# A change to a kernel

A Trainium2 kernel in raw Bass for eight cores. Each change is traced through the code before it is run; then its result is given, and at the end why.

## The inputs

From the reference program:

~~~python
D_MODEL = 1024
BATCH = 16
SEQ = 2048
DEPTH = 1
N_MOD = 9
D_FF = 2816
EPS = 1e-6
ATT_GROUPS = ((128, 1), (512, 4), (2048, 16))
ATT_HEADS_PER_GROUP = 4
ATT_HEADS = ATT_HEADS_PER_GROUP * len(ATT_GROUPS)
ATT_HEAD_DIM = 64
ATT_WIDTH = ATT_HEADS * ATT_HEAD_DIM
ATT_OUT_WIDTH = ATT_HEADS_PER_GROUP * ATT_HEAD_DIM
ALIBI_MAX = 8.0
GLA_HEADS = 4
GLA_KEY_DIM = D_MODEL // 2
GLA_VAL_DIM = D_MODEL
GLA_DK = GLA_KEY_DIM // GLA_HEADS
GLA_DV = GLA_VAL_DIM // GLA_HEADS
GLA_GATE_RANK = 16
GLA_TAU = 16.0
GLA_CHUNK = 64
IN_SPLITS = (ATT_WIDTH, ATT_WIDTH, ATT_WIDTH, GLA_KEY_DIM, GLA_KEY_DIM, GLA_VAL_DIM, GLA_VAL_DIM, GLA_GATE_RANK, D_MODEL, D_MODEL)
IN_WIDTH = sum(IN_SPLITS)
kernel_name = 'hybrid_dilated_attn_gla_macaron_adaln'
def setup_inputs(seed: int = 0) -> dict:
    key = jax.random.key(seed)
    ks = jax.random.split(key, 22)
    f32 = jnp.float32
    def nrm(k, shape, fan_in, scale=1.0):
        return jax.random.normal(k, shape, f32) * (scale * fan_in ** -0.5)
    def gain(k, shape):
        return 1.0 + 0.05 * jax.random.normal(k, shape, f32)
    return {
        'x': jax.random.normal(ks[0], (BATCH, SEQ, D_MODEL), f32),
        'c': jax.random.normal(ks[1], (BATCH, D_MODEL), f32),
        'w_mod': nrm(ks[2], (DEPTH, D_MODEL, N_MOD * D_MODEL), D_MODEL, 0.2),
        'b_mod': 0.01 * jax.random.normal(ks[3], (DEPTH, N_MOD * D_MODEL), f32),
        'g_ffn1': gain(ks[4], (DEPTH, D_MODEL)),
        'ffn1_w1': nrm(ks[5], (DEPTH, D_MODEL, D_FF), D_MODEL),
        'ffn1_w3': nrm(ks[6], (DEPTH, D_MODEL, D_FF), D_MODEL),
        'ffn1_w2': nrm(ks[7], (DEPTH, D_FF, D_MODEL), D_FF),
        'g_mix': gain(ks[8], (DEPTH, D_MODEL)),
        'w_in': nrm(ks[9], (DEPTH, D_MODEL, IN_WIDTH), D_MODEL),
        'q_norm_g': gain(ks[10], (DEPTH, ATT_HEAD_DIM)),
        'k_norm_g': gain(ks[11], (DEPTH, ATT_HEAD_DIM)),
        'gla_gate_up': nrm(ks[12], (DEPTH, GLA_GATE_RANK, GLA_KEY_DIM), GLA_GATE_RANK),
        'gla_gate_bias': 0.1 * jax.random.normal(ks[13], (DEPTH, GLA_KEY_DIM), f32),
        'gla_out_norm_g': gain(ks[14], (DEPTH, GLA_DV)),
        'w_branch_att': nrm(ks[15], (DEPTH, ATT_OUT_WIDTH, D_MODEL), ATT_OUT_WIDTH),
        'w_branch_gla': nrm(ks[16], (DEPTH, GLA_VAL_DIM, D_MODEL), GLA_VAL_DIM),
        'w_out': nrm(ks[17], (DEPTH, D_MODEL, D_MODEL), D_MODEL),
        'g_ffn2': gain(ks[18], (DEPTH, D_MODEL)),
        'ffn2_w1': nrm(ks[19], (DEPTH, D_MODEL, D_FF), D_MODEL),
        'ffn2_w3': nrm(ks[20], (DEPTH, D_MODEL, D_FF), D_MODEL),
        'ffn2_w2': nrm(ks[21], (DEPTH, D_FF, D_MODEL), D_FF),
    }
~~~

## The kernel

This version passes the check below. Parts that the changes do not touch are left out, as marked.

~~~python
import math
from contextlib import ExitStack
import numpy as np
import concourse.bass as bass
import concourse.mybir as mybir
from concourse.bass_utils import run_bass_kernel_spmd
F32 = mybir.dt.float32
BF16 = mybir.dt.bfloat16
AF = mybir.ActivationFunctionType
ALU = mybir.AluOpType
P = 128
S = 2048
D = 1024
DC = 8
NTS = 4
TS = 512
FF = 2816
FC = 22
NB = 2
EPS = 1e-6
ATT_GROUPS = ((128, 1), (512, 4), (2048, 16))
OFF_AQ, OFF_AK, OFF_AV = 0, 768, 1536
OFF_GQ, OFF_GK, OFF_GV, OFF_GR, OFF_GD, OFF_GA, OFF_GG = 2304, 2816, 3328, 4352, 5376, 5392, 6416
IN_W = 7440
SLOPES = [2.0 ** (-8.0 * (i + 1) / 12.0) for i in range(12)]
C_ID, C_STEP, C_CAUS = 0, 128, 512
# ... lines 27 to 33 stand in the diff
        self.lastw = {}
        self.readers = {}
        self.dcount = {}
        self.group_slots = set()
    def _deps(self, reads, writes):
        deps = set()
        for k in reads:
            t = self.lastw.get(k)
            if t is not None:
                deps.add(t)
        for k in writes:
            t = self.lastw.get(k)
            if t is not None:
                deps.add(t)
            deps.update(self.readers.get(k, ()))
# ... lines 49 to 55 left out
    def op(self, eng, fn, reads=(), writes=()):
        deps = self._deps(reads, writes)
        i = len(self.ops)
        self.ops.append(dict(eng=eng, fn=fn, deps=deps, dma=None, key=tuple(writes)))
        self._commit(i, reads, writes)
    def dma(self, fn, slot, reads=(), writes=(), group=False, queue="sp"):
        deps = self._deps(reads, writes)
        i = len(self.ops)
        self.dcount[slot] = self.dcount.get(slot, 0) + 1
        if group:
            self.group_slots.add(slot)
            deps = set(d for d in deps if self.ops[d]["dma"] is None or self.ops[d]["dma"][0] != slot)
        self.ops.append(dict(eng=queue, fn=fn, deps=deps, dma=(slot, self.dcount[slot]), key=tuple(writes)))
        self._commit(i, reads, writes)
    def transfer(self, old_keys, new_keys):
        toks = set()
        for k in old_keys:
            t = self.lastw.get(k)
            if t is not None:
                toks.add(t)
            toks.update(self.readers.get(k, ()))
        for k in new_keys:
            self.lastw[k] = None
            self.readers[k] = set(toks)
    @staticmethod
    def _cost(it):
        name, kw = it["fn"]
        out = kw["ap"] if name == "memset" else kw["out"]
        n = 1
        for s in out.shape[1:]:
            n *= s
        e = it["eng"]
        if it["dma"] is not None:
# ... lines 89 to 104 stand in the diff
        units = []
        unit_of = [0] * len(ops)
        lastpe = None
        for i, it in enumerate(ops):
            if it["eng"] == "pe" and lastpe is not None and ops[units[lastpe][-1]]["key"] == it["key"]:
                units[lastpe].append(i)
                unit_of[i] = lastpe
            else:
                unit_of[i] = len(units)
                units.append([i])
                if it["eng"] == "pe":
                    lastpe = unit_of[i]
        nu = len(units)
        udeps = []
        for k, u_ in enumerate(units):
# ... lines 120 to 122 left out
            d.discard(k)
            udeps.append(d)
        for k, u_ in enumerate(units):
            for d in udeps[k]:
                assert units[d][0] < u_[-1]
        eng = [ops[u_[0]]["eng"] for u_ in units]
        cost = [sum(self._cost(ops[i]) for i in u_) for u_ in units]
# ... lines 130 to 148 left out
        while left:
            best = None
            for e in self.ENG:
                q = queue[e]
                bk = None
                for pos in range(min(self.LOOK[e], len(q))):
                    k = q[pos]
                    st = free[e]
                    ok = True
                    for d in udeps[k]:
# ... lines 159 to 162 left out
                        if t > st:
                            st = t
# ... lines 165 to 172 left out
            st, e, pos, k = best
# ... lines 174 to 262 left out
def build_nc(upto=99, dbg=False, nbr=NB):
    nc = bass.Bass("TRN2", target_bir_lowering=False)
    def din(name, shape):
        return nc.dram_tensor(name, list(shape), F32, kind="ExternalInput").ap()
# ... lines 267 to 273 left out
    w_in = din("w_in", [D, IN_W])
# ... lines 275 to 287 left out
    with es:
        h = sb("h", [P, 16, D], F32)
        u = sb("u", [P, DC, S], BF16)
        arena = sb("arena", [P, 28 * 1024], BF16)
        NST = 2
        stg = [sb(f"stg{i}", [P, 2048], F32) for i in range(NST)]
        NWB = 4
# ... lines 295 to 299 left out
        t16 = [sb(f"t16_{i}", [P, TS], BF16) for i in range(NT16)]
# ... lines 301 to 309 left out
        smallT = sb("smallT", [P, 120], F32)
# ... lines 311 to 315 left out
        gsh = sb("gsh", [P, D], F32)
        rmask = sb("rmask", [P, TS], BF16)
        causM = sb("causM", [P, P], BF16)
        sc = sb("sc", [P, 2, TS], BF16)
        gdT = gsh[0:80, 0:512].bitcast(BF16)
        psum = es.enter_context(nc.psum_tensor("ps", [P, 8 * TS], F32))
# ... lines 322 to 326 left out
        bmodT = smallT[:, 0:72]
        gT = smallT[:, 72:96].rearrange("p (l n) -> p l n", l=3)
        cT = smallT[:, 96:112].rearrange("p (b n) -> p b n", b=2)
        negb = smallT[:, 112:116]
        gno = smallT[:, 116:118]
        qg = smallT[:, 118:119]
        kg = smallT[:, 119:120]
        ident = t32[2][:, 0:P]
        stepsM = cst[:, 0:384]
        KB = 512
        wbs += [arena[:, (48 + 4 * i) * KB:(52 + 4 * i) * KB] for i in range(2)]
        WX_KEYS = [("wb", NWB), ("wb", NWB + 1)]
        xt = arena[:, 24 * KB:32 * KB].bitcast(F32).rearrange("p (k d) -> p k d", k=2)
# ... lines 340 to 360 stand in the diff
        GLO_KEYS = [("g", f, t) for f in range(4) for t in range(NTS)]
        GHI_KEYS = [("g", f, t) for f in range(4, 8) for t in range(NTS)]
        GX_KEYS = [("g", f, t) for f in (6, 7) for t in range(NTS)]
        FFN_KEYS = GLO_KEYS + GHI_KEYS + W2_KEYS
# ... lines 365 to 381 stand in the diff
            cnt = dict(bank=0, t32=0, tL=0, t16=0, alt=0)
            seq = []
            def bank(hold=False):
                while cnt["bank"] % 8 in held:
                    cnt["bank"] += 1
                i = cnt["bank"] % 8
                cnt["bank"] += 1
                if hold:
                    held.add(i)
                return psum[:, i * TS:(i + 1) * TS], ("ps", i), i
# ... lines 392 to 395 left out
            def tmpL():
                i = 2 + cnt["tL"] % 2
                cnt["tL"] += 1
                return t32[i], ("t32", i)
            def tmp16():
                i = cnt["t16"] % NT16
                cnt["t16"] += 1
                return t16[i], ("t16", i)
            def alt():
                cnt["alt"] += 1
                return "act" if cnt["alt"] % 2 else "dve"
            def copy_op(eng, out, in_, reads, writes):
                if eng == "act":
                    pg.op("act", ("copy", dict(out=out, in_=in_)), reads, writes)
                else:
                    pg.op(eng, ("tensor_copy", dict(out=out, in_=in_)), reads, writes)
            def mm(out, lhsT, rhs, start, stop, reads, writes):
                pg.op("pe", ("matmul", dict(out=out, lhsT=lhsT, rhs=rhs, start=start, stop=stop)),
                      reads, writes)
            W = dict(dma=0, cast=0, stg=list(range(NST)), wb=list(range(NWB)), staged=[], ready={}, n=0, spare=1, ret=True)
# ... lines 416 to 427 left out
            def w_cast(d, st):
# ... lines 429 to 432 left out
                if isinstance(ceng, tuple):
                    a, b_ = views[0][1:]
                    mv = gsh[:, ceng[1] * b_:(ceng[1] + 1) * b_].unsqueeze(1).to_broadcast([P, a, b_])
                    wv = wbs[j][:, 0:n].rearrange("p (a b) -> p a b", a=a)
# ... lines 437 to 456 left out
            def get(src, a, b_, ceng="pool"):
                seq.append(([(src, a, b_)], ceng) if a else (src, ceng))
                k = W["n"]
                W["n"] += 1
                if order:
                    pump()
                    return W["ready"].pop(k)
                return w_cast(seq[k], w_issue(seq[k]))
            def rel(*keys):
                for k in keys:
                    if k[1] < NWB or not W["ret"]:
                        W["wb"].append(k[1])
                if order:
                    pump()
            def more_slots(old):
                pg.transfer(old, WX_KEYS)
                W["wb"] += [NWB, NWB + 1]
                W["ret"] = False
# ... lines 475 to 696 left out
            def ffn(fi, l, b, begin, ready, tail, settled=None):
# ... lines 698 to 700 left out
                def unit(w1t, w3t, fl, j, ts):
                    ensure_u(ts)
                    (w1v, w1k), (w3v, w3k) = w1t, w3t
                    sl = slice(ts * TS, (ts + 1) * TS)
# ... lines 705 to 717 left out
                for (f0, nf, last) in ((0, 8, False), (8, 8, False), (16, 6, True)):
# ... lines 719 to 728 left out
                    if f0 == 0:
                        ta = tile(0)
                        tb = None
                        for tg in ((0, 1), (2,), (3,)):
# ... lines 733 to 737 left out
                            if tb is None:
                                tb = tile(1)
# ... lines 740 to 766 left out
                    for tt in range(16):
# ... lines 768 to 782 left out
                        if last:
# ... lines 784 to 787 left out
            def weave(core, dense):
                n, m = len(core), len(dense)
                i = j = 0
                while i < n or j < m:
                    if j >= m or (i < n and i * m <= j * n):
                        core[i]()
                        i += 1
                    else:
                        dense[j]()
                        j += 1
                    tick()
            def toks(dil, r, n, cnt_=P):
                st0 = r + dil * P * n
                return slice(st0, st0 + dil * (cnt_ - 1) + 1, dil)
            def tsof(dil, n, nn=1):
                if dil == 16:
                    return list(range(NTS))
# ... lines 805 to 887 stand in the diff
                if nb == 1:
                    for r0 in range(0, dil, 4):
                        uns.append([(r0 + a, 0, 1, a * P) for a in range(4)])
                else:
# ... lines 892 to 910 stand in the diff
                        if nb == 1:
                            sv = stepsM[:, 0:P].unsqueeze(1).to_broadcast([P, 4, P])
                            pv_, tv = [z.rearrange("p (a f) -> p a f", a=4) for z in (ps_, t32[hh][:])]
                        elif w_ == 512:
                            sv = stepsM[:, 0:256].unsqueeze(1).to_broadcast([P, 2, 256])
                            pv_, tv = [z.rearrange("p (a f) -> p a f", a=2) for z in (ps_, t32[hh][:])]
                        else:
                            sv, pv_, tv = stepsM[:, 0:w_], ps_[:, 0:w_], t32[hh][:, 0:w_]
                        pg.op("dve", ("scalar_tensor_tensor", dict(out=tv, in0=sv, scalar=cs[hh], in1=pv_,
                                                                   op0=ALU.mult, op1=ALU.add)), [psk, "cst"], [("t32", hh)])
                        ei = (m % 2) * 2 + hh
                        pg.op("act", ("activation", dict(out=t16[ei][:, 0:w_], in_=t32[hh][:, 0:w_], func=AF.Exp)),
                              [("t32", hh)], [("t16", ei)])
# ... lines 924 to 942 stand in the diff
                def pv(m):
                    un = uns[m]
                    for idx, (r, n, nq, o) in enumerate(un):
# ... lines 946 to 966 stand in the diff
                        scores(m)
                units.append(lambda: step(0))
# ... lines 969 to 990 stand in the diff
                c0 = TS if ts == 3 else 0
                return gdT[gd_pb(ts):gd_pb(ts) + 16, c0:c0 + TS]
            def gd_dense():
                st_ = {}
                def one(ts):
                    if ts == 0:
                        st_["w"] = get(kc_view(w_in, OFF_GD, 16), DC, 16)
                    wv, wk = st_["w"]
                    pd, pdk, _ = bank()
                    pb_ = gd_pb(ts)
                    for kc in range(DC):
                        mm(pd[pb_:pb_ + 16, :], wv[:, kc, :], u[:, kc, ts * TS:(ts + 1) * TS], kc == 0, kc == DC - 1,
                           [wk, ("u", ts)], [pdk])
                    copy_op("act", gd_ap(ts), pd[pb_:pb_ + 16, :], [pdk], [("gd", ts)])
                    if ts == 3:
                        rel(wk)
                return [lambda ts=ts: one(ts) for ts in range(NTS)]
            GW = {}
            def gla_dense(s):
                hh, ts = s // 4, s % 4
                p = s % 2
                sl = slice(ts * TS, (ts + 1) * TS)
                et, ek = t32[2 * ((s + 1) % 2)], ("t32", 2 * ((s + 1) % 2))
                bt, bk = t32[2 * ((s + 1) % 2) + 1], ("t32", 2 * ((s + 1) % 2) + 1)
                def gates():
# ... lines 1016 to 1031 left out
                    pg.op("act", ("activation", dict(out=ebl[:, p, :], in_=bt[:, 127:512:128], func=AF.Exp,
                                                     scale=-1.0 / 16)), [bk], [("ebl", p)])
                    pg.op("act", ("activation", dict(out=bt[:], in_=bt[:], func=AF.Exp, scale=1.0 / 16)), [bk], [bk])
                def proj(i):
                    (wq, wk2), wk = GW["qk"]
                    w_ = (wq, wk2)[i]
                    pq, pqk, _ = bank()
                    for kc in range(DC):
                        mm(pq, w_[:, kc, :], u[:, kc, sl], kc == 0, kc == DC - 1, [wk, ("u", ts)], [pqk])
                    dst, dk, m_, mk = ((qd[p], ("qd", p), et, ek), (ki[p], ("ki", p), bt, bk))[i]
# ... lines 1042 to 1044 left out
                st_ = {}
                def vproj(c4):
                    wv, wk = GW["v"]
                    if c4 % 2 == 0:
                        st_["b"] = bank(True)
                    pv_, pvk, bi = st_["b"]
# ... lines 1051 to 1068 left out
            def gla_core(s):
                hh, ts = s // 4, s % 4
                p = s % 2
                sl = slice(ts * TS, (ts + 1) * TS)
                st_ = {}
                def c1():
# ... lines 1075 to 1081 left out
                    pt, ptk, bi = bank()
# ... lines 1083 to 1088 left out
                def c2():
# ... lines 1090 to 1113 left out
                def c3(c4):
# ... lines 1115 to 1117 left out
                    po, pok, bi = st_[c4 // 2]
# ... lines 1119 to 1126 left out
                    if c4 == 3:
                        pg.op("act", ("activation", dict(out=orr[:, p, :], in_=oss[:, p, :], func=AF.Ln, bias=kst[:, 0:1],
                                                         scale=1.0 / 256)), [("oss", p), "kst0"], [("orr", p)])
                        pg.op("act", ("activation", dict(out=orr[:, p, :], in_=orr[:, p, :], func=AF.Exp, scale=-0.5)),
                              [("orr", p)], [("orr", p)])
                        for q4 in range(4):
                            po, pok, bi = st_[q4 // 2]
# ... lines 1134 to 1138 left out
                def c4_():
                    pt, ptk, bi = bank()
                    for dv in range(2):
                        for c4 in range(4):
                            o0 = bi * 2 * TS + dv * TS + c4 * P
                            pg.op("pe", ("transpose", dict(out=psum16[:, o0:o0 + P], in_=on[:, c4, dv * P:(dv + 1) * P],
                                                           identity=ident_bf[:])), [("on", c4), "identbf"], [ptk])
                    copy_op("dve" if s % 2 else "act", ogla[:, hh * 2:hh * 2 + 2, sl],
                            psum16[:, bi * 2 * TS:(bi + 1) * 2 * TS].rearrange("p (a t) -> p a t", a=2),
                            [ptk], [("ogla", hh, ts)])
                return [c1, c2] + [lambda c4=c4: c3(c4) for c4 in range(4)] + [c4_]
            def gr_dense(hh):
                st_ = {}
                def one(ts, dv):
                    if "w" not in st_:
                        st_["w"] = get(kc_view(w_in, OFF_GR + hh * 256, 256), DC, 256)
                    wv, wk = st_["w"]
                    sl = slice(ts * TS, (ts + 1) * TS)
                    pr, prk, _ = bank()
                    for kc in range(DC):
                        mm(pr, wv[:, kc, dv * P:(dv + 1) * P], u[:, kc, sl], kc == 0, kc == DC - 1, [wk, ("u", ts)], [prk])
                    sg, sgk = tmpL()
                    pg.op("act", ("activation", dict(out=sg[:], in_=pr, func=AF.Silu)), [prk], [sgk])
                    og = ogla[:, hh * 2 + dv, sl]
                    pg.op("dve", ("scalar_tensor_tensor", dict(out=og, in0=sg[:], scalar=gno[:, dv:dv + 1], in1=og,
                                                               op0=ALU.mult, op1=ALU.mult)),
                          [sgk, "smallT", ("ogla", hh, ts)], [("ogla", hh, ts)])
                    if ts == 3 and dv == 1:
# ... lines 1167 to 1206 stand in the diff
                    co = gla_core(s)
                    c1, c2, c3s, c4_ = co[0], co[1], co[2:6], co[6]
                    core = [c1] + carry + [c2] + c3s
                    carry = [c4_]
                    if s < 15:
                        weave(core, gla_dense(s + 1))
                    else:
                        weave(core + carry, grs)
                weave([], gr_dense(2) + gr_dense(3))
            def merge_out(b):
                wba_all = w_branch_att.rearrange("(kc p) d -> p kc d", p=P)
                def gate(wgv, wgk, j, ts):
                    sl = slice(ts * TS, (ts + 1) * TS)
                    p1, p1k, _ = bank()
                    for kc in range(DC):
                        mm(p1, wgv[:, kc, j * P:(j + 1) * P], u[:, kc, sl], kc == 0, kc == DC - 1, [wgk, ("u", ts)], [p1k])
                    sa, sak = tmp32()
                    pg.op("act", ("activation", dict(out=sa[:], in_=p1, func=AF.Tanh, scale=0.5)), [p1k], [sak])
                    return sa, sak
                for th in range(2):
                    for dp in range(4):
                        c0 = dp * 256
                        wga, wgak = get(kc_view(w_in, OFF_GA + c0, 256), DC, 256)
                        wba, wbak = get(wba_all[:, :, c0:c0 + 256], 2, 256)
                        for j in range(2):
                            dc = dp * 2 + j
                            for t2 in range(2):
                                ts = th * 2 + t2
                                sl = slice(ts * TS, (ts + 1) * TS)
# ... lines 1236 to 1242 stand in the diff
                                    op0=ALU.add, op1=ALU.mult)), [p2k, sak], [("mg", dc, t2)])
                                tick()
                        rel(wgak, wbak)
                        wgg, wggk = get(kc_view(w_in, OFF_GG + c0, 256), DC, 256)
                        wbg, wbgk = get(kc_view(w_branch_gla, c0, 256), DC, 256)
                        for j in range(2):
                            dc = dp * 2 + j
                            for t2 in range(2):
                                ts = th * 2 + t2
                                sl = slice(ts * TS, (ts + 1) * TS)
                                sa, sak = gate(wgg, wggk, j, ts)
                                p2, p2k, _ = bank()
                                for kc in range(DC):
                                    mm(p2, wbg[:, kc, j * P:(j + 1) * P], ogla[:, kc, sl], kc == 0, kc == DC - 1,
                                       [wbgk, ("ogla", kc // 2, ts)], [p2k])
                                m2, m2k = tmpL()
                                pg.op("dve", ("scalar_tensor_tensor", dict(out=m2[:], in0=sa[:], scalar=1.0, in1=p2,
                                                                           op0=ALU.add, op1=ALU.mult)), [p2k, sak], [m2k])
                                pg.op("dve", ("tensor_tensor", dict(
                                    out=merged[:, dc, t2 * TS:(t2 + 1) * TS], in0=merged[:, dc, t2 * TS:(t2 + 1) * TS],
                                    in1=m2[:], op=ALU.add)), [m2k, ("mg", dc, t2)], [("mg", dc, t2)])
                                tick()
                        rel(wggk, wbgk)
                    if th == 0:
                        pg.transfer([("ogla", hh, t) for hh in (2, 3) for t in (0, 1)], XS2_KEYS)
                    wo_all = w_out.rearrange("(kc p) d -> p kc d", p=P)
                    for dh in range(2):
# ... lines 1270 to 1273 left out
                        for t8 in range(8):
                            tt = th * 8 + t8
                            po, pok, _ = bank()
                            for kc in range(DC):
                                wv, wk = wos[kc // 4]
# ... lines 1279 to 1286 left out
                        rel(wos[0][1], wos[1][1])
# ... lines 1288 to 1297 left out
                norm_tile(0, 0, tt, 99)
            ensure_u(1)
            for tt in range(8, 16):
                defer(tt // 4, lambda tt=tt: norm_tile(0, 0, tt, 99))
            for b in range(nbr):
                if b == 0:
                    more_slots([])
                ffn(0, 0, b, fewer_slots, lambda: pg.transfer(WX_KEYS, XS_KEYS), lambda tt: norm_tile(1, b, tt, 2))
                run_bg(len(bg))
# ... lines 1307 to 1317 stand in the diff
                    if more:
                        pg.transfer(GX_KEYS, XT_KEYS)
                        load_xt(b + 1, 0)
                        load_xt(b + 1, 1)
                def tail(tt, b=b):
                    if more and tt < 8:
                        norm_tile(0, b + 1, tt, 2, xt[:, tt % 2, :], ("xt", tt % 2))
                        if tt + 2 < 8:
                            load_xt(b + 1, tt + 2)
# ... lines 1327 to 1331 left out
                ffn(1, 2, b, begin, lambda: None, tail, lambda: pg.transfer(OGLA_KEYS + XS2_KEYS, GHI_KEYS))
                if more:
                    pg.transfer(XT_KEYS, GX_KEYS)
# ... lines 1335 to 1339 left out
        pg = Prog()
        generate(pg, seq)
        pg.emit(nc, block, sems, dsems, final_waits=[f"h{i}" for i in range(16)])
# ... lines 1343 to 1388 left out
~~~

## The check

Each version is built for the chip and then run in the instruction-level simulator with its race detector on. The run must end, and the outputs must be finite and agree with the reference within bounds. A version can fail by a data race, a semaphore race, a deadlock, NaN or inf, wrong values, a read of memory that it has not written, or a refusal by the build. The simulator fills memory that was never written with NaN and refuses most reads of bytes that still belong to an earlier tile.

## Change 1, to the kernel above

~~~diff
--- before.py
+++ after.py
@@ -27,7 +27,7 @@
 C_TOT = 640
 class Prog:
     ENG = ("pe", "act", "dve", "pool", "sp")
-    LOOK = {"pe": 48, "act": 24, "dve": 24, "pool": 2, "sp": 1}
+    LOOK = {"pe": 48, "act": 24, "dve": 24, "pool": 6, "sp": 1}
     LAT = 0.12
     def __init__(self):
         self.ops = []
@@ -89,16 +89,20 @@
             return 0.1
         if e == "pe":
             w = kw["in_"] if name == "transpose" else kw["lhsT"]
-            return max(0.056, n / 2400.0 * (4 if w.dtype == F32 else 1))
+            return max(0.0255, n / 2400.0 * (4 if w.dtype == F32 else 1) + 0.0025)
         if e == "act":
             return 0.2 + n * 0.83e-3 + (0.19 if kw.get("accum_out") is not None else 0.0)
         if e == "dve":
             if name == "tensor_tensor_scan":
                 return 0.12 + n * 2.15e-3
+            if kw.get("in1") is not None and kw["out"].ap[-1][0] != 1:
+                return 0.15 + n * 1.65e-3
             return 0.15 + n * (0.3e-3 if name == "memset" else 1.05e-3)
         if name == "tensor_tensor":
             return 0.1 + n * 2.2e-3
-        return 0.1 + n * 0.85e-3
+        if name == "tensor_scalar":
+            return 0.1 + n * 3.4e-3
+        return 0.1 + n * 0.88e-3
     TAB = {"Ln": 0, "Exp": 0, "Silu": 1, "Tanh": 1}
     def _order(self):
         ops = self.ops
@@ -340,21 +344,19 @@
         XT_KEYS = [("xt", 0), ("xt", 1)]
         gbuf = arena[:, 0:32 * KB].rearrange("p (f t) -> p f t", f=8)
         w2buf = arena[:, 32 * KB:48 * KB].rearrange("p (f d) -> p f d", f=8)
-        acc = arena[:, 0:32 * KB].bitcast(F32).rearrange("p (j t) -> p j t", j=4)
+        acc = arena[:, 0:16 * KB].bitcast(F32).rearrange("p (j t) -> p j t", j=2)
         ogla = arena[:, 0:32 * KB].rearrange("p (c t) -> p c t", c=8)
-        qb = [arena[:, (32 + 8 * i) * KB:(36 + 8 * i) * KB] for i in range(2)]
-        kb = [arena[:, (36 + 8 * i) * KB:(40 + 8 * i) * KB] for i in range(2)]
-        va0 = arena[:, 48 * KB:56 * KB].rearrange("p (b f) -> p b f", b=16)
-        va1 = [stg[i].bitcast(BF16).rearrange("p (b f) -> p b f", b=16) for i in range(NST)]
-        vtmp = gsh.bitcast(BF16).rearrange("p (b f) -> p b f", b=16)
-        oatt = arena[:, 48 * KB:56 * KB].rearrange("p (c t) -> p c t", c=2)
-        qd = [arena[:, (32 + i) * KB:(33 + i) * KB] for i in range(2)]
-        ki = [arena[:, (34 + i) * KB:(35 + i) * KB] for i in range(2)]
-        gv = [arena[:, (36 + 2 * i) * KB:(38 + 2 * i) * KB].rearrange("p (c f) -> p c f", c=4) for i in range(2)]
-        Sbf = arena[:, 40 * KB:43 * KB].rearrange("p (c f) -> p c f", c=6)
-        T_ = [arena[:, (43 + i) * KB:(44 + i) * KB].bitcast(F32) for i in range(2)]
-        kt = arena[:, 45 * KB:46 * KB].rearrange("p (c f) -> p c f", c=4)
-        on = arena[:, 46 * KB:48 * KB].rearrange("p (c f) -> p c f", c=4)
+        q2 = [arena[:, o * KB:(o + 8) * KB].rearrange("p (h t) -> p h t", h=2) for o in (34, 16)]
+        kb = [arena[:, o * KB:(o + 4) * KB] for o in (42, 24)]
+        va = [arena[:, o * KB:(o + 6) * KB].rearrange("p (b f) -> p b f", b=16) for o in (46, 28)]
+        oatt = [arena[:, o * KB:(o + 4) * KB] for o in (52, 48)]
+        qd = [arena[:, (34 + i) * KB:(35 + i) * KB] for i in range(2)]
+        ki = [arena[:, (36 + i) * KB:(37 + i) * KB] for i in range(2)]
+        gv = [arena[:, (38 + 2 * i) * KB:(40 + 2 * i) * KB].rearrange("p (c f) -> p c f", c=4) for i in range(2)]
+        Sbf = arena[:, 42 * KB:45 * KB].rearrange("p (c f) -> p c f", c=6)
+        T_ = [arena[:, (45 + i) * KB:(46 + i) * KB].bitcast(F32) for i in range(2)]
+        kt = arena[:, 47 * KB:48 * KB].rearrange("p (c f) -> p c f", c=4)
+        on = arena[:, 32 * KB:34 * KB].rearrange("p (c f) -> p c f", c=4)
         am = [sc[:, i, :].rearrange("p (c f) -> p c f", c=4) for i in range(2)]
         merged = arena[:, 32 * KB:48 * KB].rearrange("p (c t) -> p c t", c=8)
         W2_KEYS = [("w2", i) for i in range(4)]
@@ -365,17 +367,18 @@
         PST_KEYS = [("pst", i) for i in range(7)]
         XS_KEYS = [("xs", k) for k in range(4)]
         XS2_KEYS = [("xs2", k) for k in range(4)]
-        ACC_KEYS = [("acc", j, t) for j in range(4) for t in range(NTS)]
-        QK_KEYS = [[(nm, ch, t) for nm in "qk" for t in range(NTS)] for ch in range(2)]
-        V_KEYS = [[("v", ch, tb) for tb in range(16)] for ch in range(2)]
-        OATT_KEYS = [("oatt", ch, t) for ch in range(2) for t in range(NTS)]
+        ACC_KEYS = [("acc", j, t) for j in range(2) for t in range(NTS)]
+        Q_KEYS = [[("q", p, t) for t in range(NTS)] for p in range(2)]
+        QZ_KEYS = [[("qz", p, t) for t in range(NTS)] for p in range(2)]
+        K_KEYS = [[("k", p, t) for t in range(NTS)] for p in range(2)]
+        V_KEYS = [[("v", p, tb) for tb in range(16)] for p in range(2)]
+        OATT_KEYS = [[("oatt", ch, t) for t in range(NTS)] for ch in range(2)]
         OGLA_KEYS = [("ogla", hh, t) for hh in range(4) for t in range(NTS)]
         GST_KEYS = [(nm, i) for nm in ("qd", "ki") for i in range(2)] + [("gv", i, c4) for i in range(2) for c4 in range(4)]
-        GSC_KEYS = [("Sbf", i) for i in range(6)] + [("T", i) for i in range(2)] + ["kt"] + \
-            [("on", c4) for c4 in range(4)]
+        GSC_KEYS = [("Sbf", i) for i in range(6)] + [("T", i) for i in range(2)] + ["kt"]
+        ON_KEYS = [("on", c4) for c4 in range(4)]
         MG_KEYS = [("mg", dc, t) for dc in range(DC) for t in range(2)]
         GD_KEYS = [("gd", t) for t in range(NTS)]
-        VT_KEYS = [("vt", i) for i in range(8)]
         def kc_view(w, c0, ncol):
             return w.rearrange("(kc p) f -> p kc f", p=P)[:, :, c0:c0 + ncol]
         def generate(pg, order):
@@ -805,83 +808,81 @@
                 if dil == 4:
                     return list(range(n, n + nn))
                 return sorted(set((n + i) // 4 for i in range(nn)))
-            AW = {}
-            va = []
-            def att_dense(gi, ch):
+            STAGES = [(ch, gi) for ch in range(2) for gi in (2, 1, 0)]
+            def att_dense(si_):
+                ch, gi = STAGES[si_]
+                p = si_ % 2
                 win, dil = ATT_GROUPS[gi]
                 nb = S // dil // P
                 units = []
+                st_ = {}
                 pq_ = {}
                 def s1(nm, ts):
                     ensure_u(ts)
-                    if (gi, nm) not in AW:
-                        AW[(gi, nm)] = get(kc_view(w_in, (OFF_AQ if nm == "q" else OFF_AK) + gi * 256, 256), DC, 256)
-                    wv, wk = AW[(gi, nm)]
+                    if "w" not in st_:
+                        st_["w"] = get([(kc_view(w_in, o + gi * 256 + ch * P, P), DC, P) for o in (OFF_AQ, OFF_AK)], 0, 0)
+                    wq, wk = st_["w"]
+                    wv = wq[0 if nm == "q" else 1]
                     pq, pqk, bi = bank(True)
                     for kc in range(DC):
-                        mm(pq, wv[:, kc, ch * P:(ch + 1) * P], u[:, kc, ts * TS:(ts + 1) * TS], kc == 0, kc == DC - 1,
+                        mm(pq, wv[:, kc, :], u[:, kc, ts * TS:(ts + 1) * TS], kc == 0, kc == DC - 1,
                            [wk, ("u", ts)], [pqk])
                     i = len(pq_) % 2
                     pg.op("act", ("activation", dict(out=sc[:, i, :], in_=pq, func=AF.Square)), [pqk], [("sc", i)])
                     pq_[(nm, ts)] = (pq, pqk, bi, i)
                 def s2(nm, ts):
                     pq, pqk, bi, i = pq_[(nm, ts)]
-                    buf, gain = (qb[ch], qg) if nm == "q" else (kb[ch], kg)
+                    sl = slice(ts * TS, (ts + 1) * TS)
+                    dst, gain = (q2[p][:, 0, sl], qg) if nm == "q" else (kb[p][:, sl], kg)
                     pss, pssk, _ = bank()
                     mm(pss, bd_bf[:], sc[:, i, :], True, True, [("sc", i), "bdbf"], [pssk])
                     r32, rk = rstd_from(pss, pssk, 1.0 / 64)
                     pg.op("dve", ("scalar_tensor_tensor", dict(
-                        out=buf[:, ts * TS:(ts + 1) * TS], in0=pq, scalar=gain[:, 0:1], in1=r32[:],
-                        op0=ALU.mult, op1=ALU.mult)), [pqk, rk, "smallT"], [(nm, ch, ts)])
+                        out=dst, in0=pq, scalar=gain[:, 0:1], in1=r32[:],
+                        op0=ALU.mult, op1=ALU.mult)), [pqk, rk, "smallT"], [(nm, p, ts)])
                     held.discard(bi)
+                    if nm == "q":
+                        pg.op("pool", ("tensor_copy", dict(out=q2[p][64:128, 1, sl], in_=q2[p][64:128, 0, sl])),
+                              [("q", p, ts)], [("qz", p, ts)])
+                        pg.op("pool", ("memset", dict(ap=q2[p][64:128, 0, sl], constant=0.0)),
+                              [("qz", p, ts)], [("q", p, ts)])
                 items = [(nm, ts) for nm in "qk" for ts in range(NTS)]
                 def qk(i):
                     if i < len(items):
                         s1(*items[i])
                     if i > 0:
                         s2(*items[i - 1])
-                    if i == len(items) and ch == 1:
-                        rel(AW[(gi, "q")][1], AW[(gi, "k")][1])
-                def first():
-                    if ch == 1:
-                        for i in range(2):
-                            pg.op("dve", ("tensor_copy", dict(
-                                out=va[1][:, i * 8:i * 8 + 8, :].rearrange("p b (x f) -> p b x f", x=4)[:, :, 0:4:3, :],
-                                in_=vtmp[:, i * 8:i * 8 + 8, :].rearrange("p b (x f) -> p b x f", x=2))),
-                                [("vt", i * 4 + q) for q in range(4)], [("v", 1, tb) for tb in range(i * 8, i * 8 + 8)])
-                    qk(0)
-                units.append(first)
-                for i in range(1, len(items) + 1):
+                    if i == len(items):
+                        rel(st_["w"][1])
+                for i in range(len(items) + 1):
                     units.append(lambda i=i: qk(i))
-                if ch == 0:
-                    blocks = [(r, n) for r in range(dil) for n in range(nb)]
-                    st_ = {}
-                    def vunit(tb):
-                        if tb == 0:
-                            st_["w"] = get(kc_view(w_in, OFF_AV + gi * 256, 256), DC, 256)
-                        wv, wk = st_["w"]
-                        r, n = blocks[tb]
-                        if tb % 2 == 0:
-                            st_["b"] = bank(True)
-                        pv, pvk, bi = st_["b"]
-                        o = (tb % 2) * 256
-                        for kc in range(DC):
-                            mm(pv[:, o:o + 256], u[:, kc, toks(dil, r, n)], wv[:, kc, :], kc == 0, kc == DC - 1,
-                               [wk] + [("u", t) for t in tsof(dil, n)], [pvk])
-                        if tb % 2 == 1:
-                            pvv = pv.rearrange("p (b f) -> p b f", b=2)
-                            e_ = alt()
-                            copy_op(e_, va[0][:, tb - 1:tb + 1, :].rearrange("p b (x f) -> p b x f", x=4)[:, :, 0:4:3, :],
-                                    pvv[:, :, 0:P].rearrange("p b (x f) -> p b x f", x=2), [pvk],
-                                    [("v", 0, tb - 1), ("v", 0, tb)])
-                            copy_op(e_, vtmp[:, tb - 1:tb + 1, :], pvv[:, :, P:2 * P], [pvk], [("vt", tb // 2)])
-                            held.discard(bi)
-                        if tb == 15:
-                            rel(wk)
-                    for tb in range(16):
-                        units.append(lambda tb=tb: vunit(tb))
+                blocks = [(r, n) for r in range(dil) for n in range(nb)]
+                def vunit(tb):
+                    if tb == 0:
+                        st_["v"] = get(kc_view(w_in, OFF_AV + gi * 256 + ch * P, P), DC, P)
+                    wv, wk = st_["v"]
+                    r, n = blocks[tb]
+                    if tb % 4 == 0:
+                        st_["b"] = bank(True)
+                    pv, pvk, bi = st_["b"]
+                    o = (tb % 4) * P
+                    for kc in range(DC):
+                        mm(pv[:, o:o + P], u[:, kc, toks(dil, r, n)], wv[:, kc, :], kc == 0, kc == DC - 1,
+                           [wk] + [("u", t) for t in tsof(dil, n)], [pvk])
+                    if tb % 4 == 3:
+                        copy_op(alt(), va[p][:, tb - 3:tb + 1, :].rearrange("p b (x f) -> p b x f", x=3)[:, :, 0:3:2, :],
+                                pv.rearrange("p (b x f) -> p b x f", b=4, x=2), [pvk],
+                                [("v", p, q) for q in range(tb - 3, tb + 1)])
+                        held.discard(bi)
+                    if tb == 15:
+                        rel(wk)
+                for tb in range(16):
+                    units.append(lambda tb=tb: vunit(tb))
                 return units
-            def att_core(gi, ch, first, last):
+            def att_core(si_):
+                ch, gi = STAGES[si_]
+                p = si_ % 2
+                first, last = gi == 2, gi == 0
                 win, dil = ATT_GROUPS[gi]
                 nb = S // dil // P
                 uns = []
@@ -892,19 +893,17 @@
                     for r in range(dil):
                         for n in range(0, nb, 2):
                             uns.append([(r, n, 2, 0), (r, n + 1, 1 if n + 2 == nb else 2, 256)])
-                Es = {}
                 po = {}
                 cs = [-SLOPES[gi * 4 + ch * 2 + hh] * dil for hh in range(2)]
                 def scores(m):
                     un = uns[m]
                     pss = [bank(), bank()]
-                    for (r, n, nq, o) in un:
-                        for hh in range(2):
-                            prt = slice(hh * 64, (hh + 1) * 64)
+                    for hh in range(2):
+                        for (r, n, nq, o) in un:
                             ps_, psk, _ = pss[hh]
-                            mm(ps_[:, o:o + nq * P], kb[ch][prt, toks(dil, r, n)], qb[ch][prt, toks(dil, r, n, nq * P)],
-                               True, True, [("q", ch, t) for t in tsof(dil, n, nq)] + [("k", ch, t) for t in tsof(dil, n)],
-                               [psk])
+                            mm(ps_[:, o:o + nq * P], kb[p][:, toks(dil, r, n)], q2[p][:, hh, toks(dil, r, n, nq * P)],
+                               True, True, [(nm, p, t) for nm in ("q", "qz") for t in tsof(dil, n, nq)] +
+                               [("k", p, t) for t in tsof(dil, n)], [psk])
                     w_ = un[-1][3] + un[-1][2] * P
                     for hh in range(2):
                         ps_, psk, _ = pss[hh]
@@ -924,19 +923,18 @@
                 def drain(qd_):
                     for hh in range(2):
                         p_, pk_, bi = po.pop((qd_, hh))
-                        j = ch * 2 + hh
                         if dil == 1:
-                            av, pv_ = acc[:, j, qd_ * TS:(qd_ + 1) * TS], p_
-                            ak = [("acc", j, qd_)]
+                            av, pv_ = acc[:, hh, qd_ * TS:(qd_ + 1) * TS], p_
+                            ak = [("acc", hh, qd_)]
                         elif dil == 4:
-                            av, pv_ = acc[:, j, toks(4, qd_, 0, 512)], p_
-                            ak = [("acc", j, t) for t in range(NTS)]
+                            av, pv_ = acc[:, hh, toks(4, qd_, 0, 512)], p_
+                            ak = [("acc", hh, t) for t in range(NTS)]
                         else:
-                            av = acc[:, j, :].rearrange("p (i c) -> p c i", c=16)[:, qd_ * 4:qd_ * 4 + 4, :]
+                            av = acc[:, hh, :].rearrange("p (i c) -> p c i", c=16)[:, qd_ * 4:qd_ * 4 + 4, :]
                             pv_ = p_.rearrange("p (a i) -> p a i", a=4)
-                            ak = [("acc", j, t) for t in range(NTS)]
+                            ak = [("acc", hh, t) for t in range(NTS)]
                         if first:
-                            pg.op("dve", ("tensor_copy", dict(out=av, in_=pv_)), [pk_], ak)
+                            copy_op("act", av, pv_, [pk_], ak)
                         else:
                             pg.op("dve", ("tensor_tensor", dict(out=av, in0=pv_, in1=av, op=ALU.add)), [pk_] + ak, ak)
                         held.discard(bi)
@@ -946,21 +944,30 @@
                         tb = r * nb + n
                         for hh in range(2):
                             ei = (m % 2) * 2 + hh
-                            c = 0
-                            while c < nq:
+                            for c in range(nq):
                                 qb_ = tb + c
                                 qd_ = qb_ // 4
-                                k_ = 1
                                 st = (qd_, hh) not in po
                                 if st:
                                     po[(qd_, hh)] = bank(True)
                                 p_, pk_, bi = po[(qd_, hh)]
-                                mm(p_[:, (qb_ % 4) * P:(qb_ % 4 + k_) * P], va[ch][:, tb, hh * P:(hh + 1) * P],
-                                   t16[ei][:, o + c * P:o + (c + k_) * P], st, tb % 4 == 3 and c == 0,
-                                   [("t16", ei), ("v", ch, tb)], [pk_])
-                                c += k_
+                                mm(p_[:, (qb_ % 4) * P:(qb_ % 4 + 1) * P], va[p][:, tb, hh * 64:hh * 64 + P],
+                                   t16[ei][:, o + c * P:o + (c + 1) * P], st, tb % 4 == 3 and c == 0,
+                                   [("t16", ei), ("v", p, tb)], [pk_])
                         if tb % 4 == 3:
                             drain(tb // 4)
+                def fin(ts):
+                    sl = slice(ts * TS, (ts + 1) * TS)
+                    r_, rk = tmpL()
+                    pg.op("act", ("activation", dict(out=r_[0:64, :], in_=acc[64:128, 0, sl], func=AF.Ln)),
+                          [("acc", 0, ts)], [rk])
+                    pg.op("act", ("activation", dict(out=r_[64:128, :], in_=acc[0:64, 1, sl], func=AF.Ln)),
+                          [("acc", 1, ts)], [rk])
+                    pg.op("act", ("activation", dict(out=r_[:], in_=r_[:], func=AF.Exp, scale=-1.0)), [rk], [rk])
+                    for hh in range(2):
+                        pr = slice(hh * 64, (hh + 1) * 64)
+                        pg.op("dve", ("tensor_tensor", dict(out=oatt[ch][pr, sl], in0=acc[pr, hh, sl], in1=r_[pr, :],
+                                                            op=ALU.mult)), [("acc", hh, ts), rk], [("oatt", ch, ts)])
                 units = []
                 def step(m):
                     if m < len(uns):
@@ -969,22 +976,11 @@
                 for m in range(len(uns)):
                     units.append(lambda m=m: step(m + 1))
                     units.append(lambda m=m: pv(m))
+                    if last and m in (2, 4, 6):
+                        units.append(lambda m=m: fin(m // 2 - 1))
+                if last:
+                    units.append(lambda: fin(3))
                 return units
-            def att_final(ch):
-                def fin(ts):
-                    sl = slice(ts * TS, (ts + 1) * TS)
-                    r_, rk = tmpL()
-                    j = ch * 2
-                    pg.op("act", ("activation", dict(out=r_[0:64, :], in_=acc[64:128, j, sl], func=AF.Ln)),
-                          [("acc", j, ts)], [rk])
-                    pg.op("act", ("activation", dict(out=r_[64:128, :], in_=acc[0:64, j + 1, sl], func=AF.Ln)),
-                          [("acc", j + 1, ts)], [rk])
-                    pg.op("act", ("activation", dict(out=r_[:], in_=r_[:], func=AF.Exp, scale=-1.0)), [rk], [rk])
-                    for hh in range(2):
-                        pr = slice(hh * 64, (hh + 1) * 64)
-                        pg.op("dve", ("tensor_tensor", dict(out=oatt[pr, ch, sl], in0=acc[pr, j + hh, sl], in1=r_[pr, :],
-                                                            op=ALU.mult)), [("acc", j + hh, ts), rk], [("oatt", ch, ts)])
-                return [lambda ts=ts: fin(ts) for ts in range(NTS)]
             def gd_pb(ts):
                 return 0 if ts == 3 else 32 * ts
             def gd_ap(ts):
@@ -1167,40 +1163,33 @@
                         rel(wk)
                 return [lambda ts=ts, dv=dv: one(ts, dv) for ts in range(NTS) for dv in range(2)]
             def mixing(b):
-                AW.clear()
                 GW.clear()
-                pg.transfer(GLO_KEYS + GHI_KEYS, ACC_KEYS)
-                pg.transfer(W2_KEYS, QK_KEYS[0] + QK_KEYS[1])
-                pg.transfer(["Gb"], VT_KEYS)
-                W["spare"] = 0
-                si = W["stg"].pop(0)
-                va[:] = [va0, va1[si]]
-                pg.transfer([("stg", si)], V_KEYS[1])
-                pg.op("pool", ("memset", dict(ap=va[1][:, :, 64:192], constant=1.0)), [], V_KEYS[1])
+                pg.transfer(GLO_KEYS, ACC_KEYS)
+                pg.transfer(GHI_KEYS, Q_KEYS[1] + QZ_KEYS[1] + K_KEYS[1])
+                pg.transfer(GHI_KEYS + W2_KEYS, V_KEYS[1])
+                pg.transfer(W2_KEYS, Q_KEYS[0] + QZ_KEYS[0] + K_KEYS[0])
+                pg.transfer(["Gb"], GD_KEYS)
+                for p in (1, 0):
+                    pg.op("pool", ("memset", dict(ap=q2[p][0:64, 1, :], constant=0.0)), [],
+                          [("qz", p, t) for t in range(NTS)])
+                pg.op("pool", ("memset", dict(ap=va[1][:, :, 64:128], constant=1.0)), [], V_KEYS[1])
                 def ones_a():
-                    pg.transfer(XS_KEYS, V_KEYS[0])
-                    pg.op("pool", ("memset", dict(ap=va[0][:, :, 64:192], constant=1.0)), [], V_KEYS[0])
-                stages = [(gi, ch) for gi in (2, 1, 0) for ch in range(2)]
-                d0 = att_dense(*stages[0])
+                    pg.transfer(W2_KEYS + XS_KEYS, V_KEYS[0])
+                    pg.transfer(XS_KEYS, OATT_KEYS[0])
+                    pg.op("pool", ("memset", dict(ap=va[0][:, :, 64:128], constant=1.0)), [], V_KEYS[0])
+                d0 = att_dense(0)
                 weave([], d0[0:9] + [ones_a] + d0[9:])
-                for i, (gi, ch) in enumerate(stages):
-                    core = att_core(gi, ch, gi == 2, gi == 0)
-                    if i + 1 < len(stages):
-                        weave(core, att_dense(*stages[i + 1]))
+                for i in range(6):
+                    core = att_core(i)
+                    if i < 5:
+                        weave(core, att_dense(i + 1))
                     else:
-                        pg.transfer(VT_KEYS, GD_KEYS)
-                        pg.transfer(QK_KEYS[0], GST_KEYS)
-                        pg.transfer(V_KEYS[0], OATT_KEYS)
-                        f0 = att_final(0)
-                        n = len(core) // 4
-                        core = sum([core[k * n:(k + 1) * n] + [f0[k]] for k in range(4)], []) + core[4 * n:]
+                        pg.transfer(Q_KEYS[0] + QZ_KEYS[0], GST_KEYS)
+                        pg.transfer(K_KEYS[0] + V_KEYS[0], GSC_KEYS)
+                        pg.transfer(V_KEYS[0], OATT_KEYS[1])
                         weave(core, gd_dense() + gla_dense(0))
-                pg.transfer(V_KEYS[1], [("stg", si)])
-                W["stg"].append(si)
-                W["spare"] = 1
-                pg.transfer(QK_KEYS[1], GSC_KEYS)
-                weave(att_final(1), [])
-                pg.transfer(ACC_KEYS, OGLA_KEYS)
+                pg.transfer(V_KEYS[1], ON_KEYS)
+                pg.transfer(ACC_KEYS + Q_KEYS[1] + QZ_KEYS[1] + K_KEYS[1] + V_KEYS[1], OGLA_KEYS)
                 carry = []
                 grs = gr_dense(0) + gr_dense(1)
                 for s in range(16):
@@ -1236,7 +1225,7 @@
                                 sa, sak = gate(wga, wgak, j, ts)
                                 p2, p2k, _ = bank()
                                 for c2 in range(2):
-                                    mm(p2, wba[:, c2, j * P:(j + 1) * P], oatt[:, c2, sl], c2 == 0, c2 == 1,
+                                    mm(p2, wba[:, c2, j * P:(j + 1) * P], oatt[c2][:, sl], c2 == 0, c2 == 1,
                                        [wbak, ("oatt", c2, ts)], [p2k])
                                 pg.op("dve", ("scalar_tensor_tensor", dict(
                                     out=merged[:, dc, t2 * TS:(t2 + 1) * TS], in0=sa[:], scalar=1.0, in1=p2,
@@ -1307,11 +1296,11 @@
                 mixing(b)
                 pg.transfer(GD_KEYS, ["Gb"])
                 make_Gb(1, b)
-                pg.transfer(GST_KEYS + GSC_KEYS, MG_KEYS)
+                pg.transfer(GST_KEYS + GSC_KEYS + ON_KEYS, MG_KEYS)
                 merge_out(b)
                 pg.transfer(OGLA_KEYS, GLO_KEYS + GHI_KEYS)
                 pg.transfer(MG_KEYS, W2_KEYS)
-                more_slots(OATT_KEYS)
+                more_slots(OATT_KEYS[0] + OATT_KEYS[1])
                 make_Gb(2, b)
                 more = b + 1 < nbr
                 def begin(b=b):
~~~

### Trace

1. The hunks, in order.
- `LOOK["pool"]` 2→6 and the `_cost` constants: order of issue only.
- Arena map (unit `KB` = 512 bf16 = 1 KiB): `acc` 0–16, `q2` 34–42 / 16–24, `kb` 42–46 / 24–28, `va` 46–52 / 28–34, `oatt` 52–56 / 48–52, `qd` 34–36, `ki` 36–38, `gv` 38–42, `Sbf` 42–45, `T_` 45–47, `kt` 47–48, `on` 32–34.
- Keys: `Q_KEYS`, `QZ_KEYS`, `K_KEYS`, `ON_KEYS`, `OATT_KEYS` per channel; `VT_KEYS` removed.
- `att_dense`: stage parity `p`, packed q/k weights, Pool copy and memset on `q2`, four v blocks per bank.
- `att_core`: 128-row scores, `acc[:, hh]`, first drain on ScalarE, `fin` inlined.
- `mixing`, `merge_out`, batch loop: transfers and `oatt[c2]`.

2. Shapes. `q2`: 8·512 = 2·2048. `kb`, `oatt`: 2048. `va`: 3072 = 16·192. `acc`: 8192 bf16 = 2·2048 fp32. The `vunit` copy writes `[P,4,2,64]` through `0:3:2` from 512 = 4·2·64 PSUM columns. `get([...], 0, 0)` packs 2·8·128 = 2048 elements, the size of a slot, and `proj` already unpacks such a pair: `(wq, wk2), wk = GW["qk"]`. The highest range ends at 56 = 28·1024/512, the arena's end.

3. Split of q. Is every byte of `q2[p]` written before `scores`? Plane 0 comes from the DVE op, all 128 partitions, key `("q", p, ts)`. `q2[p][64:128, 1, sl]` comes from the Pool copy, `q2[p][0:64, 1, :]` from the memset in `mixing`, both under `qz`. The memset of `[64:128, 0, sl]` writes `("q", p, ts)`, whose readers include the copy, and reads `qz`. The Trainium skill page "GPSIMD Engine Reference" warns that consecutive Pool instructions are no barrier; the edge is recorded, and the lines of `emit` that turn it into a wait are left out. Both operands are SBUF and start at partition 64, legal for Pool. Head 0 then contracts against rows 0–63 of k, head 1 against rows 64–127.

4. PV and `fin`. `va[p][:, tb, hh*64:hh*64+P]` is `[v0|ones]` for hh 0 and `[ones|v1]` for hh 1, so the sums land in `acc[64:128, 0]` and `acc[0:64, 1]`, which `fin` reads. With dil 1, `uns` has 8 entries; `pv(1)` ends at tb 3 and drains quad 0, `pv(3)` quad 1, `pv(5)` quad 2, `pv(7)` quad 3. `fin(0)`, `fin(1)`, `fin(2)` follow m = 2, 4, 6 and `fin(3)` comes last. Stage 3's first drain writes all `("acc", hh, t)` keys, so it waits for stage 2's `fin` reads. `fin` uses `tmpL` (t32[2], t32[3]) and consumes it inside one unit. In stage 5 `gla_dense(0)` also uses `et, bt = t32[2], t32[3]`. The old code wove `f0[k]` there with n = 17//4 = 4, placing them at core indices 4, 9, 14, 19. The new list is step0, (step, pv)×3, `fin(0)` at 7, then 12, 17, 20. The positions moved. Whether one falls between `gates` and `proj` depends on the unit list `gla_dense` returns, which is left out; this stays open.

5. Entry transfers. `gbuf` f covers 4f–4f+4: GLO 0–16 → `acc`; GHI 16–32 → `q2[1]`, `kb[1]`; `va[1]` 28–34 takes `GHI_KEYS + W2_KEYS`. `q2[0]`, `kb[0]` lie in `w2buf` 32–48. `va[0]` 46–52 takes `W2_KEYS + XS_KEYS`, `oatt[0]` 52–56 `XS_KEYS`; the old `va0` 48–56 took `XS_KEYS` at the same point. `transfer` leaves the old keys intact, so repeated sources work. Each range is covered.

6. Stage 5 (p = 1) transfers. Stage 4 (p = 0) is fully recorded by then. `qd`, `ki`, `gv` 34–42 equal `q2[0]`: covered by `Q_KEYS[0] + QZ_KEYS[0]`. `Sbf`, `T_`, `kt` 42–48 lie on `kb[0]` and the head of `va[0]`: covered. `oatt[1]` 48–52 lies on `va[0]`: `pg.transfer(V_KEYS[0], OATT_KEYS[1])`. After the weave, `on` 32–34 takes `V_KEYS[1]`, and `ogla` 0–32 takes acc, q, qz, k and v of parity 1, matching 0–16, 16–24, 24–28, 28–32.

7. Exit. `merged` 32–48 takes `GST_KEYS + GSC_KEYS + ON_KEYS`. The last readers of `q2[0]`, `kb[0]`, `va[0]` pass through those keys: a write depends on the inherited tokens, and an unwritten key keeps them. `more_slots` hands 48–56 over from both `oatt` key sets. For batch 1 the three memsets run again after fresh transfers, so ones and zeros are rewritten.

8. `gsh`. `pg.transfer(["Gb"], GD_KEYS)` now runs at the start of `mixing`, the spot of the old `["Gb"] → VT_KEYS`. With `vtmp` gone, nothing printed touches `gsh` before `gd_dense` in stage 5. The removed staging block took `W["spare"]` and one `stg` slot; both slots now stay with the weight pump, and no other view of `stg` remains in the diff.

9. Weight slots. A stage holds the q/k slot until `qk(8)` releases it, then the v slot from tb 0 to 15: one at a time, against `NWB = 4`. Each `get` has its `rel`.

10. PSUM, the question of bank reuse. `scores` takes two unheld banks, and the matmuls, DVE reads and Exp follow inside one unit, so rotation cannot intervene. Held banks: `po` 2 (a unit with nq = 2 at tb 3 opens quad 1 before quad 0 drains, so 4), `pq` up to 2 or `vunit` 1. That makes at most 6 held and 2 free, which `scores` needs. In `vunit` four groups each start with `start=True` in one bank, but each runs kc 0–7 to its end before the next begins; the skill page "PSUM — Partial Sum Buffer" states that `first_mm` clears bits and not data, and that matmuls complete in program order. The scores now use the full 128 rows, so no row tiles share a bank. The first drain on ScalarE is the only reader of its `po` bank under `pk_`.

11. PE grouping in `_order`. Consecutive PE ops with equal `key` merge into a unit, with `assert units[d][0] < u_[-1]`, which holds since dependences point backward. `vunit` merges tb groups when no other PE op lies between; their inputs are `wk` and `("u", t)`, produced without waiting on that bank. In `scores` all ops of one hh now merge, with inputs written a stage earlier. In `pv`, merged ops read `t16` produced by earlier score units. No cycle forms from the printed lines. A wider Pool window picks only units whose dependences are placed.

12. Weighing. No step shows a fault certain on every schedule. The riskiest new access is `fin(ts)` of stage 5 writing `oatt[1]` over `va[0]`, closed by `pg.transfer(V_KEYS[0], OATT_KEYS[1])`. The open point is step 4's shift of `fin` against `et`/`bt`, which would give wrong values if it landed between `gates` and `proj`; the printed lines do not show that. The forecast is a pass.

Verdict before the run: it passes the check (chance of passing: 66 in 100).

### Result

The version failed with a data race.

~~~text
RaceCondition: Serialization hazard (Pool instruction with Q7 core 4 reading SBUF partitions 64-79 then Pool instruction with Q7 core 0 reading SBUF partitions 64-79): the earlier instruction is Pool instruction #71 and engine Pool is only synchronized with Pool instructions through #68 when the current instruction issues; two Q7 cores both reading, or both writing, the same 16 SBUF partitions at the same time can corrupt data and hang the Pool engine (seen on trn2 hardware). Make the Pool engine wait for the earlier instruction's completion before it issues the current one.
Earlier instruction:
I-32223 :  PL TensorCopy out=[dt.bfloat16@wb1_set:[[2048, 128], [1, 1024]]] in=[dt.float32@stg0_set:[[2048, 128], [1, 1024]]]  update:S[s_pool]++1
Current instruction:
I-32227 :  PL TensorCopy out=[dt.bfloat16@arena_set+1854464:[[28672, 64], [1, 512]]] in=[dt.bfloat16@arena_set+1852416:[[28672, 64], [1, 512]]]  update:S[s_pool]++1
~~~

## Trying a fix

Core 4 belongs to the earlier instruction, I-32223: a Pool cast of 128 partitions from `stg0` to `wb1`, in which core 4 reads partitions 64-79. Core 0 belongs to I-32227, 64 partitions wide. Its arena input offset is 1852416 = 64·28672 + 34·512, so it is the copy from `q2[0][64:128, 0, sl]` with ts 0; cores count from that start, so core 0 reads 64-79. The two share no key, so no dependence makes Pool wait for #71; it is synchronized only through #68. The change's `pg.op("pool", ("tensor_copy", ...` in `s2` set this off, and the memset beside it, also starting at 64, repeats the slip. A repair must keep Pool operands from starting at 64. DVE takes both operations without extra Pool waits; the printed Pool memsets in `mixing` start at 0 and stay.

~~~diff
--- before.py
+++ after.py
@@ -843,7 +843,7 @@
                     held.discard(bi)
                     if nm == "q":
-                        pg.op("pool", ("tensor_copy", dict(out=q2[p][64:128, 1, sl], in_=q2[p][64:128, 0, sl])),
+                        pg.op("dve", ("tensor_copy", dict(out=q2[p][64:128, 1, sl], in_=q2[p][64:128, 0, sl])),
                               [("q", p, ts)], [("qz", p, ts)])
-                        pg.op("pool", ("memset", dict(ap=q2[p][64:128, 0, sl], constant=0.0)),
+                        pg.op("dve", ("memset", dict(ap=q2[p][64:128, 0, sl], constant=0.0)),
                               [("qz", p, ts)], [("q", p, ts)])
                 items = [(nm, ts) for nm in "qk" for ts in range(NTS)]
~~~

No printed Pool operand then starts at partition 64, so the two core maps no longer cross. The keys still order the scaling operation, copy and memset on DVE; that needs `emit` to wait on same-engine dependences, likely since `merge_out` already chains DVE operations. `_cost` knows both names, and no bank is added. The remaining risk is a hidden second fault, above all the moved `fin` against `et` and `bt`, or a wrong arena handover. A pass is more likely. Chance of passing: 80 in 100.

The patched version passed the check.

The run confirms that with the copy and its neighbouring memset on DVE no fault remains in the simulator; the patched version was not run on a chip. The fault is cured. The memset's move was not tested alone. "A repair must keep Pool operands from starting at 64" is too strong: the message accepts a Pool wait on the earlier instruction.

## Why change 1 failed

The rule comes from the message: two Q7 cores must not both read, or both write, the same 16 partitions at once, whatever the tensors. The printed Pool operations of the passing kernel span 128 partitions from 0, so each core kept its own group and needed no wait against its neighbours. On trn2 such an overlap has been seen to corrupt data and hang the engine; whether the cores meet depends on timing.

The trace in hindsight. Step 3 reached the line and closed it: "Both operands are SBUF and start at partition 64, legal for Pool." It checked only the keyed edge from copy to memset and never looked at the copy's other neighbours on Pool, although `get`, whose default is `ceng="pool"`, is called in the same `att_dense`. Step 12 therefore named the wrong riskiest access.

The `fin` indices of step 4 (4, 9, 14, 19 and 7, 12, 17, 20) recount correctly, and the patched version keeps that placement, so the open point was no fault in the simulator.

To carry over. When a change adds or moves a Pool compute instruction, count the Q7 cores from the start partition of each operand. List the Pool instructions that can still be running when it issues, including those that share no buffer or key. Check that a wait on completion separates the two wherever different cores would both read, or both write, the same 16 partitions.
